# Ordering the in-place opening normalisation of FT on the vector engine against the scalar engine's scale-and-shift of the same tiles

A Trainium2 kernel in raw Bass, reviewed for correctness before it was run.

## The reference

~~~python
import jax, jax.numpy as jnp
from jax import lax
import numpy as np
import math
D_MODEL = 2048
BATCH = 1
SEQ = 256
DEPTH = 1
ROPE_THETA = 500000.0
NORM_EPS = 1e-6
BLOCK = 128
MAX_POS_OFFSET = 1024
MLA_HEADS = D_MODEL // 128
MLA_NOPE = 128
MLA_ROPE = 64
MLA_V = 128
MLA_QK = MLA_NOPE + MLA_ROPE
MLA_KV_RANK = D_MODEL // 4
MLA_WIDTH = MLA_HEADS * MLA_V
DIL_GROUPS = ((128, 1), (512, 4), (2048, 16))
DIL_N_GROUPS = 3
DIL_HEADS = D_MODEL // 256
DIL_HEAD_DIM = 128
DIL_ROT = DIL_HEAD_DIM // 4
DIL_WIDTH = DIL_HEADS * DIL_HEAD_DIM
DIL_QKV = 3 * DIL_N_GROUPS * DIL_WIDTH
IN_SIZES = (MLA_HEADS * MLA_QK, MLA_KV_RANK + MLA_ROPE, MLA_WIDTH, DIL_QKV, DIL_WIDTH, D_MODEL, D_MODEL)
IN_SPLITS = (3072, 3648, 5696, 14912, 15936, 17984)
IN_TOTAL = 20032
def rms_norm(x, g):
    xf = x.astype(jnp.float32)
    y = xf * lax.rsqrt(jnp.mean(jnp.square(xf), axis=-1, keepdims=True) + NORM_EPS)
    return (y * g.astype(jnp.float32)).astype(x.dtype)
def rotary(x, positions):
    r = x.shape[-1]
    inv_freq = 1.0 / (ROPE_THETA ** (jnp.arange(0, r, 2, dtype=jnp.float32) / r))
    ang = positions.astype(jnp.float32)[:, :, None, None] * inv_freq
    cos, sin = jnp.cos(ang), jnp.sin(ang)
    xf = x.astype(jnp.float32)
    x1, x2 = xf[..., : r // 2], xf[..., r // 2:]
    return jnp.concatenate([x1 * cos - x2 * sin, x2 * cos + x1 * sin], axis=-1).astype(x.dtype)
def partial_rotary(x, positions):
    return jnp.concatenate([rotary(x[..., :DIL_ROT], positions), x[..., DIL_ROT:]], axis=-1)
def causal_dense_attention(q, k, v):
    B, S, H, Dk = q.shape
    n_blk = S // BLOCK
    scale = Dk ** -0.5
    qb = jnp.moveaxis(q.reshape(B, n_blk, BLOCK, H, Dk), 1, 0)
    k_pos = jnp.arange(S)
    def one_block(args):
        q_blk, blk = args
        s = jnp.einsum('bqhd,bkhd->bhqk', q_blk, k, preferred_element_type=jnp.float32) * scale
        q_pos = blk * BLOCK + jnp.arange(BLOCK)
        s = jnp.where(k_pos[None, :] <= q_pos[:, None], s, -jnp.inf)
        p = jax.nn.softmax(s, axis=-1)
        return jnp.einsum('bhqk,bkhd->bqhd', p.astype(v.dtype), v)
    out = lax.map(one_block, (qb, jnp.arange(n_blk)))
    return jnp.moveaxis(out, 0, 1).reshape(B, S, H, v.shape[-1])
def dilated_group_attention(q, k, v, window, dilation):
    B, S, H, D = q.shape
    n_steps = window // dilation
    span = dilation * BLOCK
    s_pad = -(-S // span) * span
    n_blk = s_pad // span
    def to_blocks(t):
        t = jnp.pad(t, ((0, 0), (0, s_pad - S), (0, 0), (0, 0)))
        t = jnp.swapaxes(t.reshape(B, s_pad // dilation, dilation, H, D), 1, 2)
        return t.reshape(B, dilation, n_blk, BLOCK, H, D)
    def with_prev(t):
        prev = jnp.pad(t[:, :, :-1], ((0, 0), (0, 0), (1, 0), (0, 0), (0, 0), (0, 0)))
        return jnp.concatenate([prev, t], axis=3)
    qb = to_blocks(q)
    kb = with_prev(to_blocks(k))
    vb = with_prev(to_blocks(v))
    s = jnp.einsum('brnqhd,brnkhd->brnhqk', qb, kb, preferred_element_type=jnp.float32) * (D ** -0.5)
    q_idx = BLOCK + jnp.arange(BLOCK)[:, None]
    k_idx = jnp.arange(2 * BLOCK)[None, :]
    rel = q_idx - k_idx
    band = (rel >= 0) & (rel <= n_steps)
    has_prev = (jnp.arange(n_blk) > 0)[:, None, None] | (k_idx >= BLOCK)[None]
    valid = band[None] & has_prev
    s = jnp.where(valid[None, None, :, None], s, -jnp.inf)
    m = jnp.max(s, axis=-1, keepdims=True)
    e = jnp.exp(s - m)
    l = jnp.sum(e, axis=-1, keepdims=True)
    o = jnp.einsum('brnhqk,brnkhd->brnqhd', (e / l).astype(v.dtype), vb)
    lse = jnp.swapaxes((m + jnp.log(l))[..., 0], 3, 4)
    def from_blocks(t):
        t = t.reshape((B, dilation, s_pad // dilation) + t.shape[4:])
        t = jnp.swapaxes(t, 1, 2)
        return t.reshape((B, s_pad) + t.shape[3:])[:, :S]
    return from_blocks(o), from_blocks(lse)
def mla_branch(q_all, kv_a, positions, g_kv, w_kv_b):
    B, S, _ = q_all.shape
    q = q_all.reshape(B, S, MLA_HEADS, MLA_QK)
    q = jnp.concatenate([q[..., :MLA_NOPE], rotary(q[..., MLA_NOPE:], positions)], axis=-1)
    c_kv = rms_norm(kv_a[..., :MLA_KV_RANK], g_kv)
    k_pe = rotary(kv_a[..., MLA_KV_RANK:][:, :, None, :], positions)
    kv = jnp.einsum('bsr,rhe->bshe', c_kv, w_kv_b.reshape(MLA_KV_RANK, MLA_HEADS, MLA_NOPE + MLA_V))
    k = jnp.concatenate([kv[..., :MLA_NOPE], jnp.broadcast_to(k_pe, (B, S, MLA_HEADS, MLA_ROPE))], axis=-1)
    v = kv[..., MLA_NOPE:]
    return causal_dense_attention(q, k, v).reshape(B, S, MLA_WIDTH)
def dilated_branch(qkv, positions):
    B, S, _ = qkv.shape
    qkv = qkv.reshape(B, S, 3, DIL_N_GROUPS * DIL_HEADS, DIL_HEAD_DIM)
    q = partial_rotary(qkv[:, :, 0], positions).reshape(B, S, DIL_N_GROUPS, DIL_HEADS, DIL_HEAD_DIM)
    k = partial_rotary(qkv[:, :, 1], positions).reshape(B, S, DIL_N_GROUPS, DIL_HEADS, DIL_HEAD_DIM)
    v = qkv[:, :, 2].reshape(B, S, DIL_N_GROUPS, DIL_HEADS, DIL_HEAD_DIM)
    outs, lses = [], []
    for g, (window, dilation) in enumerate(DIL_GROUPS):
        o, lse = dilated_group_attention(q[:, :, g], k[:, :, g], v[:, :, g], window, dilation)
        outs.append(o)
        lses.append(lse)
    wts = jax.nn.softmax(jnp.stack(lses, axis=0), axis=0)
    o = jnp.sum(wts[..., None] * jnp.stack(outs, axis=0).astype(jnp.float32), axis=0)
    return o.astype(qkv.dtype).reshape(B, S, DIL_WIDTH)
def first_inputs(seed: int = 0) -> dict:
    key = jax.random.key(seed)
    ks = jax.random.split(key, 16)
    def nrm(k, shape, fan_in):
        return jax.random.normal(k, shape, jnp.float32) * (fan_in ** -0.5)
    x = jax.random.normal(ks[0], (BATCH, SEQ, D_MODEL), jnp.float32)
    c = jax.random.normal(ks[1], (BATCH, D_MODEL), jnp.float32)
    offset = jax.random.randint(ks[2], (BATCH, 1), 0, MAX_POS_OFFSET, dtype=jnp.int32)
    positions = jnp.arange(SEQ, dtype=jnp.int32)[None, :] + offset
    w_ada = nrm(ks[3], (DEPTH, D_MODEL, 3 * D_MODEL), D_MODEL)
    b_ada = 0.02 * jax.random.normal(ks[4], (DEPTH, 3 * D_MODEL), jnp.float32)
    g_pre = 1.0 + 0.02 * jax.random.normal(ks[5], (DEPTH, D_MODEL), jnp.float32)
    g_post = 1.0 + 0.02 * jax.random.normal(ks[6], (DEPTH, D_MODEL), jnp.float32)
    w_in = nrm(ks[7], (DEPTH, D_MODEL, IN_TOTAL), D_MODEL)
    g_kv = 1.0 + 0.02 * jax.random.normal(ks[8], (DEPTH, MLA_KV_RANK), jnp.float32)
    w_kv_b = nrm(ks[9], (DEPTH, MLA_KV_RANK, MLA_HEADS * (MLA_NOPE + MLA_V)), MLA_KV_RANK)
    w_mla_proj = nrm(ks[10], (DEPTH, MLA_WIDTH, D_MODEL), MLA_WIDTH)
    w_dil_proj = nrm(ks[11], (DEPTH, DIL_WIDTH, D_MODEL), DIL_WIDTH)
    w_o = nrm(ks[12], (DEPTH, D_MODEL, D_MODEL), D_MODEL)
    return {'x': x, 'c': c, 'positions': positions, 'w_ada': w_ada, 'b_ada': b_ada,
            'g_pre': g_pre, 'g_post': g_post, 'w_in': w_in, 'g_kv': g_kv, 'w_kv_b': w_kv_b,
            'w_mla_proj': w_mla_proj, 'w_dil_proj': w_dil_proj, 'w_o': w_o}
def first_block(x, c, positions, w_ada, b_ada, g_pre, g_post, w_in, g_kv, w_kv_b,
              w_mla_proj, w_dil_proj, w_o):
    for layer in range(DEPTH):
        mod = jnp.einsum('bd,de->be', jax.nn.silu(c), w_ada[layer]) + b_ada[layer]
        shift, scale, gate = jnp.split(mod, 3, axis=-1)
        h = rms_norm(x, g_pre[layer]) * (1.0 + scale[:, None, :]) + shift[:, None, :]
        proj = jnp.einsum('bsd,de->bse', h, w_in[layer])
        q_mla, kv_a, z_mla, qkv_dil, z_dil, gl_mla, gl_dil = jnp.split(proj, IN_SPLITS, axis=-1)
        a = mla_branch(q_mla, kv_a, positions, g_kv[layer], w_kv_b[layer]) * jax.nn.silu(z_mla)
        y_mla = jnp.einsum('bse,ed->bsd', a, w_mla_proj[layer])
        bb = dilated_branch(qkv_dil, positions) * jax.nn.silu(z_dil)
        y_dil = jnp.einsum('bse,ed->bsd', bb, w_dil_proj[layer])
        merged = jax.nn.sigmoid(gl_mla) * y_mla + jax.nn.sigmoid(gl_dil) * y_dil
        out = jnp.einsum('bsd,de->bse', merged, w_o[layer])
        x = x + gate[:, None, :] * rms_norm(out, g_post[layer])
    return x
DEPTH_2 = 2
N_A_LAYERS = DEPTH_2 // 2
N_B_LAYERS = DEPTH_2 - N_A_LAYERS
HEAD_DIM = 128
N_HEADS = D_MODEL // HEAD_DIM
N_KV_A = 4
GROUP_A = N_HEADS // N_KV_A
IDX_HEADS = 16
IDX_DIM = 64
INDEX_TOPK = 256
PLE_DIM = 256
ROPE_THETA_2 = 10000.0
A_BLOCK = 64
B_BLOCK = 128
LN_EPS = 1e-5
DN_ALPHA = (2 * DEPTH_2) ** 0.25
DN_BETA = (8 * DEPTH_2) ** -0.25
ATTN_W = N_HEADS * HEAD_DIM
KV_W_A = N_KV_A * HEAD_DIM
A_SPLITS = (ATTN_W, KV_W_A, KV_W_A, ATTN_W, IDX_HEADS * IDX_DIM, IDX_HEADS, IDX_DIM)
A_IN_WIDTH = sum(A_SPLITS)
NEG_BIG = -1e30
def _split(h, sizes):
    idx, acc = [], 0
    for s in sizes[:-1]:
        acc += s
        idx.append(acc)
    return jnp.split(h, idx, axis=-1)
def _layer_norm(x, g, b):
    xf = x.astype(jnp.float32)
    mu = jnp.mean(xf, axis=-1, keepdims=True)
    var = jnp.mean(jnp.square(xf - mu), axis=-1, keepdims=True)
    y = (xf - mu) * lax.rsqrt(var + LN_EPS) * g.astype(jnp.float32) + b.astype(jnp.float32)
    return y.astype(x.dtype)
def _rope(x, pos):
    half = x.shape[-1] // 2
    inv = ROPE_THETA_2 ** (-jnp.arange(half, dtype=jnp.float32) / half)
    ang = pos.astype(jnp.float32)[..., None] * inv
    cos = jnp.cos(ang)[:, :, None, :]
    sin = jnp.sin(ang)[:, :, None, :]
    xf = x.astype(jnp.float32)
    x1, x2 = xf[..., :half], xf[..., half:]
    return jnp.concatenate([x1 * cos - x2 * sin, x2 * cos + x1 * sin], axis=-1).astype(x.dtype)
def _to_blocks(a, blk):
    b, s = a.shape[0], a.shape[1]
    return a.reshape(b, s // blk, blk, *a.shape[2:]).swapaxes(0, 1)
def _dsa_mixer(x, pos, w_in, w_out):
    B, S, _ = x.shape
    h = x @ w_in
    q, k, v, g, qi, wi, ki = _split(h, A_SPLITS)
    q = _rope(q.reshape(B, S, N_HEADS, HEAD_DIM), pos)
    k = _rope(k.reshape(B, S, N_KV_A, HEAD_DIM), pos)
    v = v.reshape(B, S, N_KV_A, HEAD_DIM)
    qi = _rope(qi.reshape(B, S, IDX_HEADS, IDX_DIM), pos)
    ki = _rope(ki.reshape(B, S, 1, IDX_DIM), pos)[:, :, 0]
    wi = wi.astype(jnp.float32) * (IDX_HEADS ** -0.5 * IDX_DIM ** -0.5)
    k_top = min(INDEX_TOPK, S // 4)
    n_blk = S // A_BLOCK
    key_pos = jnp.arange(S)
    scale = HEAD_DIM ** -0.5
    def block(args):
        i, qb, qib, wib = args
        t = i * A_BLOCK + jnp.arange(A_BLOCK)
        dots = jnp.einsum('bqhd,bsd->bqhs', qib, ki, preferred_element_type=jnp.float32)
        score = jnp.einsum('bqhs,bqh->bqs', jax.nn.relu(dots), wib)
        causal = key_pos[None, :] <= t[:, None]
        score = jnp.where(causal[None], score, NEG_BIG)
        _, sel = lax.top_k(score, k_top)
        valid = sel <= t[None, :, None]
        ks = jax.vmap(lambda kb, ib: kb[ib])(k, sel)
        vs = jax.vmap(lambda vb, ib: vb[ib])(v, sel)
        qg = qb.reshape(B, A_BLOCK, N_KV_A, GROUP_A, HEAD_DIM)
        s = jnp.einsum('bqgrd,bqkgd->bqgrk', qg, ks, preferred_element_type=jnp.float32) * scale
        s = jnp.where(valid[:, :, None, None, :], s, -jnp.inf)
        pr = jax.nn.softmax(s, axis=-1).astype(vs.dtype)
        o = jnp.einsum('bqgrk,bqkgd->bqgrd', pr, vs)
        return o.reshape(B, A_BLOCK, ATTN_W)
    o = lax.map(block, (jnp.arange(n_blk), _to_blocks(q, A_BLOCK),
                        _to_blocks(qi, A_BLOCK), _to_blocks(wi, A_BLOCK)))
    o = o.swapaxes(0, 1).reshape(B, S, ATTN_W)
    return (o * jax.nn.silu(g)) @ w_out
def _stick_breaking_mixer(x, k, v, w_q, w_out):
    B, S, _ = x.shape
    q, g = _split(x @ w_q, (ATTN_W, ATTN_W))
    q = q.reshape(B, S, N_HEADS, HEAD_DIM)
    n_blk = S // B_BLOCK
    key_pos = jnp.arange(S)
    scale = HEAD_DIM ** -0.5
    def block(args):
        i, qb = args
        t = i * B_BLOCK + jnp.arange(B_BLOCK)
        z = jnp.einsum('bqhd,bshd->bhqs', qb, k, preferred_element_type=jnp.float32) * scale
        strict = (key_pos[None, :] < t[:, None])[None, None]
        log_keep = jnp.where(strict, jax.nn.log_sigmoid(-z), 0.0)
        between = lax.cumsum(log_keep, axis=3, reverse=True) - log_keep
        a = jnp.where(strict, jnp.exp(jax.nn.log_sigmoid(z) + between), 0.0)
        o = jnp.einsum('bhqs,bshd->bqhd', a.astype(v.dtype), v)
        return o.reshape(B, B_BLOCK, ATTN_W)
    o = lax.map(block, (jnp.arange(n_blk), _to_blocks(q, B_BLOCK)))
    o = o.swapaxes(0, 1).reshape(B, S, ATTN_W)
    return (o * jax.nn.silu(g)) @ w_out
def second_inputs(seed: int = 0) -> dict:
    key = jax.random.key(seed)
    ks = jax.random.split(key, 14)
    f32 = jnp.float32
    d_in = D_MODEL ** -0.5
    x = jax.random.normal(ks[0], (BATCH, SEQ, D_MODEL), f32)
    p = jax.random.normal(ks[1], (DEPTH_2, BATCH, SEQ, PLE_DIM), f32)
    offs = jax.random.randint(ks[2], (BATCH, 1), 0, 4096, dtype=jnp.int32)
    positions = (offs + jnp.arange(SEQ, dtype=jnp.int32)[None, :]).astype(jnp.int32)
    w_in_a = jax.random.normal(ks[3], (N_A_LAYERS, D_MODEL, A_IN_WIDTH), f32) * d_in
    w_out_a = jax.random.normal(ks[4], (N_A_LAYERS, ATTN_W, D_MODEL), f32) * (ATTN_W ** -0.5 * DN_BETA)
    w_q_b = jax.random.normal(ks[5], (N_B_LAYERS, D_MODEL, 2 * ATTN_W), f32) * d_in
    w_kv_b = jax.random.normal(ks[6], (D_MODEL, 2 * ATTN_W), f32) * d_in
    w_out_b = jax.random.normal(ks[7], (N_B_LAYERS, ATTN_W, D_MODEL), f32) * (ATTN_W ** -0.5 * DN_BETA)
    ln_g = 1.0 + 0.02 * jax.random.normal(ks[8], (DEPTH_2, D_MODEL), f32)
    ln_b = 0.02 * jax.random.normal(ks[9], (DEPTH_2, D_MODEL), f32)
    w_ple = jax.random.normal(ks[10], (DEPTH_2, PLE_DIM, D_MODEL), f32) * PLE_DIM ** -0.5
    w_ple_gate = jax.random.normal(ks[11], (DEPTH_2, D_MODEL, D_MODEL), f32) * d_in
    return {"x": x, "p": p, "positions": positions,
            "w_in_a": w_in_a, "w_out_a": w_out_a,
            "w_q_b": w_q_b, "w_kv_b": w_kv_b, "w_out_b": w_out_b,
            "ln_g": ln_g, "ln_b": ln_b, "w_ple": w_ple, "w_ple_gate": w_ple_gate}
def second_block(x, p, positions, w_in_a, w_out_a, w_q_b, w_kv_b, w_out_b,
              ln_g, ln_b, w_ple, w_ple_gate):
    B, S, _ = x.shape
    k_b = None
    v_b = None
    for i in range(DEPTH_2):
        if i < N_A_LAYERS:
            y = _dsa_mixer(x, positions, w_in_a[i], w_out_a[i])
        else:
            j = i - N_A_LAYERS
            y = _stick_breaking_mixer(x, k_b, v_b, w_q_b[j], w_out_b[j])
        x = _layer_norm(DN_ALPHA * x + y, ln_g[i], ln_b[i])
        x = x + (p[i] @ w_ple[i]) * jax.nn.sigmoid(x @ w_ple_gate[i])
        if i == N_A_LAYERS - 1:
            kb, vb = _split(x @ w_kv_b, (ATTN_W, ATTN_W))
            k_b = kb.reshape(B, S, N_HEADS, HEAD_DIM)
            v_b = vb.reshape(B, S, N_HEADS, HEAD_DIM)
    return x
def setup_inputs(seed=0):
    out = dict(first_inputs(seed))
    for name, value in second_inputs(seed + 1).items():
        if name != "x":
            out[name + "_2"] = value
    return out
def reference(
    x, c, positions, w_ada, b_ada, g_pre, g_post, w_in, g_kv, w_kv_b, w_mla_proj, w_dil_proj,
    w_o, p_2, positions_2, w_in_a_2, w_out_a_2, w_q_b_2, w_kv_b_2, w_out_b_2, ln_g_2, ln_b_2,
    w_ple_2, w_ple_gate_2,
):
    x = first_block(
        x, c, positions, w_ada, b_ada, g_pre, g_post, w_in, g_kv, w_kv_b, w_mla_proj,
        w_dil_proj, w_o,
    )
    return second_block(
        x, p_2, positions_2, w_in_a_2, w_out_a_2, w_q_b_2, w_kv_b_2, w_out_b_2, ln_g_2, ln_b_2,
        w_ple_2, w_ple_gate_2,
    )
_drawn_inputs = setup_inputs
def setup_inputs(seed=0):
    import zlib
    import numpy as np
    out = dict(_drawn_inputs(seed))
    spreads = {}
    factors = {'g_pre': 4.191, 'g_post': 5.315, 'g_kv': 8.0}
    for name, (base, spread) in spreads.items():
        noise = np.random.default_rng([zlib.crc32(name.encode()), seed]).standard_normal(out[name].shape)
        drawn = base * np.exp(spread * noise) if base else spread * noise
        out[name] = __import__('jax').numpy.asarray(drawn.astype(out[name].dtype))
    for name, factor in factors.items():
        out[name] = (out[name] * factor).astype(out[name].dtype)
    return out
~~~

## The kernel before

This version failed with a data race:

~~~text
RaceCondition: Single-core race (core 0)
READ(FT_62) without proper synchronization with prior op WRITE(FT_62) which is Activation instruction #12, but this READ is only synchronized with Activation instructions through #11.
Prior Instruction I-12683 : ACT Activation wait:S[modulated]>=2 out=[dt.float32@FT_62_set:[[4096, 128], [1, 256]]] in=[dt.float32@FT_62_set:[[4096, 128], [1, 256]], dt.float32@dil_71_set+7712:[[9216, 128], [1, 1]], dt.float32@small_68_set+40:[[64, 128], [1, 1]], 0] func=ActivationFunctionType.Identity  update:S[h_ready]++1
Current Instruction I-16224 : DVE TensorTensor wait:S[vector_step]>=1 out=[dt.float32@FT_62_set:[[4096, 128], [1, 256]]] in=[dt.float32@FT_62_set:[[4096, 128], [1, 256]], dt.float32@dil_71_set+6656:[[9216, 128], [1, 256]]] op=AluOpType.mult 
~~~

Parts that the change does not touch are left out, as marked.

~~~python
from contextlib import ExitStack
from collections import deque
import numpy as np
import concourse.bass as bass
from concourse import mybir
F32 = mybir.dt.float32
F32R = mybir.dt.float32r
I32 = mybir.dt.int32
ALU = mybir.AluOpType
ACT = mybir.ActivationFunctionType
AX = mybir.AxisListType.X
T = 256
D = 2048
KT = D // 128
NEG = -1e30
EPS = 1e-6
LN_EPS = 1e-5
ALPHA = 4 ** 0.25
INV_2PI = float(np.float32(1.0 / (2.0 * np.pi)))
MAGIC = 12582912.0
PI_A = 6.28125
PI_B = float(np.float32(np.round((2.0 * np.pi - PI_A) * 2.0 ** 22) / 2.0 ** 22))
PI_C = float(np.float32(2.0 * np.pi - PI_A - PI_B))
NRAW = 5
NADA = 4
NSPL = 3
AHEAD = NSPL - 1
R_MLA = (0, 32)
R_DIL = (32, 16)
R_A = (48, 64)
R_IDX = (112, 32)
NFREQ = 144
def inverse_frequencies():
# ... lines 34 to 37 left out
    def second(half):
        e = -np.arange(half, dtype=f) / f(half)
        return np.power(f(10000.0), e).astype(f)
    return np.concatenate([first(64), first(32), second(64), second(32)])[None, :].astype(f)
def mask_table():
    q = np.arange(T)[:, None]
    k = np.arange(T)[None, :]
    rel = q - k
    causal = rel >= 0
# ... lines 47 to 51 left out
STARTED = (2, 0, 3, 1, 4, 5, 6, 7, 8, 9, GATE0)
RESIDENT = (0, 1)
PARTIAL = (9, 2, 3, 4, 5, GATE0, 6, 7, 8)
OPENING = 4
OPEN_SLOTS = (*((n, 0) for n in STARTED), (0, 2), (1, 2), (2, 2), (3, 2),
# ... lines 57 to 59 left out
SEGMENTS = {n: ((0, 2), (2, 8), (8, 12)) for n in PARTIAL}
SPARED = (3, 4, 6)
WHOLE = frozenset([*range(OPENING), 6, 9, 12, 15, 18, 21, 27, 33, 39, 45])
SOURCES = {"w_in": ("w_in", 0), "w_ada": ("w_ada", 0), "w_kv_b": ("w_kv_b", 0), "w_mla": ("w_mla_proj", 0),
           "w_dil": ("w_dil_proj", 0), "w_o": ("w_o", 0), "w_a": ("w_in_a_2", 0), "w_oa": ("w_out_a_2", 0),
           "w_qb": ("w_q_b_2", 0), "w_kvb": ("w_kv_b_2", None), "w_ob": ("w_out_b_2", 0),
           "w_ple0": ("w_ple_2", 0), "w_ple1": ("w_ple_2", 1), "w_pg0": ("w_ple_gate_2", 0),
           "w_pg1": ("w_ple_gate_2", 1)}
# ... lines 68 to 135 left out
def packed_weights(inputs):
    parts = []
    for kind, w, c0, cols, k in weight_plan():
        name, layer = SOURCES[w]
        a = np.asarray(inputs[name])
        a = a if layer is None else a[layer]
        if kind == "ada":
            parts.append(a[:, c0:c0 + 128].T.reshape(-1))
# ... lines 144 to 147 left out
BEHIND = {
# ... lines 149 to 187 left out
AFTER = {
    9: "open.1 rst.1", 13: "open.2", 17: "open.3", 20: "rst.2", 22: "late.0", 24: "rot.0", 30: "rst.3", 40: "open.4",
    42: "open.5", 46: "open.6", 48: "rot.1", 50: "rot.2", 52: "rot.3", 54: "rot.4", 64: "open.7",
    66: "p1.0", 304: "p2.0", 345: "r1.0", 346: "r1.1", 347: "r1.2", 348: "r1.3",
# ... lines 192 to 198 left out
def job_kinds():
    kind = {"dil0": "dil", "dil1": "dil", "lat": "lat", "kpe": "kpe", "sd": "silu", "sm": "silu", "gg": "gg",
            "key": "key", "topk": "topk", "ka": "qk", "xr3": "xr", "open": "open", "late": "late", "rot": "rot", "rst": "rst",
            "p1": "p1", "p2": "p2", "p3": "p3", "rms": "rms", "ln": "ln", "lb": "lb", "pl": "pl"}
    for n in range(4):
# ... lines 204 to 211 left out
KIND = job_kinds()
# ... lines 213 to 347 left out
NAT_RUNS = frozenset([f"d{u}{x}{g}" for u in range(2) for x in "qk" for g in range(3)] + ["kv0", "ka"]
# ... lines 349 to 351 left out
class Order:
# ... lines 353 to 372 left out
    def raw_homes(self):
        held, taken = {}, {"w": 0, "ada": 0}
        self.home, self.before, self.nth = [], [], []
        for n, block in enumerate(self.plan):
# ... lines 377 to 381 left out
            else:
                b = taken["w"] % NRAW
                taken["w"] += 1
            prev, count = held.get(b, (None, 0))
            self.home.append(b)
            self.before.append(prev)
# ... lines 388 to 425 left out
    def counts(self):
# ... lines 427 to 430 left out
        for kind, a, b in self.walk:
            if kind == "slot":
# ... lines 433 to 438 left out
                if self.slots[a][1] + 2 == self.runs[name][3]:
                    count["half"] += 1
                    self.half[name] = count["half"]
                    if name in NAT_RUNS:
                        self.nat[name] = (len(self.seen_nat) + 1) % 2
                        self.nat_before[name] = self.seen_nat[-2] if len(self.seen_nat) > 1 else None
                        self.seen_nat.append(name)
            elif kind == "piece":
# ... lines 447 to 454 left out
def first_and_second_block(nc, i, out):
# ... lines 456 to 462 left out
    def sem(name):
        return ctx.enter_context(nc.semaphore(name))
    def sb(name, where, shape, dt=F32):
        return nc.alloc_sbuf_tensor_at(name, shape, dt, offset=where)
    P = [ctx.enter_context(nc.psum_tensor(f"G{n}", [128, 512], F32)) for n in range(4)]
    P += [ctx.enter_context(nc.psum_tensor(f"A{n}", [128, 512], F32)) for n in range(4)]
# ... lines 469 to 471 left out
    XH = sb("XH", 53376, [128, KT, T], F32R)
    XL = sb("XL", 69760, [128, KT, T], F32R)
    FT = sb("FT", 86144, [128, KT, T])
# ... lines 475 to 490 left out
    cs = dil[:, 4096:6144]
    rst = dil[:, 6656:6912]
    ang = dil[:, 6912:7200].rearrange("p (h f) -> p h f", h=2)
    turns = dil[:, 7200:7488].rearrange("p (h f) -> p h f", h=2)
# ... lines 495 to 499 left out
    BH = sb("BH", 157312, [128, 8, T], F32R)
    BL = sb("BL", 165504, [128, 8, T], F32R)
# ... lines 502 to 514 left out
    CH = sb("CH", 210688, [128, 4, T], F32R)
    CL = sb("CL", 214784, [128, 4, T], F32R)
# ... lines 517 to 519 left out
    GL = [dil[:, 4096 * n:4096 * n + 4096].rearrange("p (q n) -> p q n", q=2) for n in range(2)]
    Xn = sb("Xn", 173696, [128, 2, D])
    GG = sb("GG", 190080, [128, D])
# ... lines 523 to 525 left out
    sq = sb("sq", 218752, [128, 512])
    rc = [sb(f"rc{n}", 202368 + 2048 * n, [128, 512]) for n in range(2)]
    rd = [sb(f"rd{n}", 206464 + 2048 * n, [128, 512]) for n in range(2)]
    CP = sb("CP", 210560, [128, 3072])
    st2 = sb("st2", 222848, [128, 96])
    pen = sb("pen", 223232, [128, 384])
    kTa = dil[:, 0:1024].rearrange("p (h t) -> p h t", h=4)
    Va = dil[:, 1024:2048].rearrange("p (q n) -> p q n", q=2)
    qTa = dil[:, 2048:3072].rearrange("p (h t) -> p h t", h=4)
    Gd = [dil[:, 3072 + 1024 * n:4096 + 1024 * n].rearrange("p (q n) -> p q n", q=2) for n in range(2)]
    S2 = dil[:, 5120:6656]
    E2 = dil[:, 6656:8192]
    C2 = CP[:, 0:1536]
    PT2 = CP[:, 1536:3072]
    LB = CP[:, 0:D]
    PL = CP[:, D:3072].rearrange("p (q n) -> p q n", q=2)
    LG = GG
    score_sum = C2[:, 0:512].rearrange("p (q t) -> p q t", q=2)
    kzi = C2[:, 512:1024].rearrange("p (q t) -> p q t", q=2)
    qiT = FT[:, 8:16, :]
    wi = st2[:, 32:64].rearrange("p (h n) -> p h n", h=2)
    m8 = st2[:, 64:80].rearrange("p (h n) -> p h n", h=2)
    strict = masks[:, 1, :]
    ln_stats = small[:, 0:48].rearrange("p (h c s) -> p h c s", h=2, c=4)
    ln_mean = small[:, 48:52].rearrange("p (h s) -> p h s", h=2)
    raw_landed = [sem(f"raw_landed{n}") for n in range(NRAW + NADA + OPENING)]
    c_landed, cols_landed, inv_landed, pos_landed = sem("c_landed"), sem("cols_landed"), sem("inv_landed"), sem("pos_landed")
    x_landed = [sem(f"x_landed{n}") for n in range(4)]
    csil_landed, ident_landed, mask_landed = sem("csil_landed"), sem("ident_landed"), sem("mask_landed")
    gk_landed, gp_landed, gb_landed, x2_landed, pT_landed = (sem(f"{n}_landed") for n in ("gk", "gp", "gb", "x2", "pT"))
    strict_landed, lg_landed, lb_landed, pl_landed = (sem(f"{n}_landed") for n in ("strict", "lg", "lb", "pl"))
    spilled = {(layer, c): sem(f"spilled{layer}{c}") for layer in range(2) for c in range(4)}
    out_landed = [sem(f"out_landed{n}") for n in range(4)]
    slot_done, half_done, side_full, squares_summed = (sem(n) for n in ("slot_done", "half_done", "side_full", "squares_summed"))
    moved = [sem(f"moved_G{n}") for n in range(4)] + [sem(f"moved_A{n}") for n in range(4)]
    hi_done, lo_done, modulated, gated = (sem(n) for n in ("hi_done", "lo_done", "modulated", "gated"))
    x_hi, x_lo, side_hi, rows_made, rows_gp = (sem(n) for n in ("x_hi", "x_lo", "side_hi", "rows_made", "rows_gp"))
    squared, sq_added, rst_root, h_ready = (
        sem(n) for n in ("squared", "sq_added", "rst_root", "h_ready"))
    csil_done, ang_done, ang_abs, ang_cos, tables = (sem(n) for n in ("csil_done", "ang_done", "ang_abs", "ang_cos", "tables"))
    ones_set, kz_set, kzi_set = sem("ones_set"), sem("kz_set"), sem("kzi_set")
    cos_done, roped, doubled, negmaxed, exped, silued, mv_copied = (
        sem(n) for n in ("cos_done", "roped", "doubled", "negmaxed", "exped", "silued", "mv_copied"))
    lat_squared, lat_sum, lat_root, lat_normed = (sem(n) for n in ("lat_squared", "lat_sum", "lat_root", "lat_normed"))
    row_squared, rms_sum, rms_root, ln_var, ln_root, ln_ready, row_scaled, gained = (
        sem(n) for n in ("row_squared", "rms_sum", "rms_root", "ln_var", "ln_root", "ln_ready", "row_scaled", "gained"))
    log_made, decayed, ranked, penned = (sem(n) for n in ("log_made", "decayed", "ranked", "penned"))
    ple_added, vector_step, scalar_step = sem("ple_added"), sem("vector_step"), sem("scalar_step")
    def operand(name):
        return {"X": (XH, XL), "C": (CH, CL), "B": (BH, BL), "P": (None, None)}[runs[name][1]]
    def whole_operand(name):
        return pT[:, 2 * int(name[2]):2 * int(name[2]) + 2, :] if name[:2] == "pe" else FT
    def heads4(b, hf):
        return b[:, hf, :].rearrange("p (h d) -> p h d", h=4)
    def score_place(qb, h):
        if qb == 0:
            return A0, h * 128, h * 128
        return (A1, A3)[h // 2], (h % 2) * 256, 512 + h * 256
    def head_tiles(S):
        return [S[:, score_place(qb, h)[2] + 128 * kb:score_place(qb, h)[2] + 128 * kb + 128]
                for qb in range(2) for h in range(4) for kb in range(qb + 1)]
    def transposed(job):
        if job[0] == "d":
            return (dqT, dkT)[job[2] == "k"][:, int(job[3])].rearrange("p h t -> p (h t)")
        if job[0] == "m":
            p = int(job[3])
            return (mqT[:, 3 * p:3 * p + 3, :] if job[2] == "q" else mkT[:, 2 * p:2 * p + 2, :]).rearrange("p h t -> p (h t)")
        if job[0:2] == "qi":
            c = int(job[2])
            return qiT[:, 3 * c:3 * c + (3, 3, 2)[c], :].rearrange("p h t -> p (h t)")
        return (qTa if job[1] == "q" else kTa)[:, :, :].rearrange("p h t -> p (h t)")
    def rope_parts(job):
        kind = KIND[job]
        if job == "kpe":
            return [(kpe[:, hf, 0:64].rearrange("p (h d) -> p h d", h=1), 0,
                     kpe[:, hf, 128:192].rearrange("p (h d) -> p h d", h=1), 1, R_MLA) for hf in range(2)]
# ... lines 602 to 614 left out
    def rope_views(job, hf):
# ... lines 616 to 621 left out
        tb = (rd if late else rb)[hf][:, 0:width].rearrange("p (h s r) -> p h s r", h=heads, s=2)
        c = cosT[:, hf, f0:f0 + r][:, None, None, :].to_broadcast([128, heads, 2, r])
        s = sinT[:, hf, f0:f0 + r][:, None, :].to_broadcast([128, heads, r])
        return x, ta, tb, c, s, dst.rearrange("p h (s r) -> p h s r", s=2)
    def shift_no(k):
# ... lines 627 to 647 left out
    def tensor_program():
# ... lines 649 to 655 left out
        def open_products():
            for kk in range(2):
                pe.wait_ge(h_ready, kk + 1)
                for x, n in enumerate(STARTED[:OPENING]):
                    name = slots[x][0]
# ... lines 661 to 665 left out
                    for hf in range(2):
                        ins = pe.matmul(P[use[name][hf][0]][:, :], FT[:, kk, hf * 128:(hf + 1) * 128],
                                        raw[o.home[o.blocks[x]]][:, kk * 512:(kk + 1) * 512],
                                        start=(kk == 0), stop=(kk == 1 and n not in RESIDENT))
# ... lines 670 to 694 left out
        def first_phase_ready(s, name, k):
            if s in o.whole:
                pe.wait_ge(h_ready, k + 2)
            else:
                pe.wait_ge(x_lo, k // 2 + 1)
# ... lines 700 to 934 left out
            elif kind == "xr":
                c = int(job[2])
                pe.wait_ge(ple_added, 2 * c + 2)
                srcs = [Xn[:, hf, (4 * c + k) * 128:(4 * c + k + 1) * 128] for k in range(4) for hf in range(2)]
                for n, f in enumerate(fill[(job, step)]):
                    transposes(f, srcs[4 * n:4 * n + 4])
            elif kind == "p1":
                pe.wait_ge(ident_landed, 16)
        first_rows()
        for n in range(2):
            pe.wait_ge(sq_added, n + 1)
            for k in range(4):
                ins = pe.matmul(P[3][:, 0:T], ones[:, :], sqx[:, 8 * n + k, :], start=(n + k == 0), stop=(n + k == 4))
        ins.then_inc(squares_summed, 1)
        for _ in range(12):
            pe.matmul(P[2][:, 0:T], ones[:, :], sqx[:, 0, :], start=True, stop=True)
        open_products()
        for kind, a, b in o.walk:
            if kind == "slot" and a >= OPENING:
                slot(a)
            elif kind == "piece":
                piece(a, b)
    def scalar_program():
        ac = nc.scalar
        step_no = [0]
        def own(ins):
            ins.then_inc(scalar_step, 1)
            step_no[0] += 1
            return step_no[0]
        def squares(n):
            ac.wait_ge(x_landed[n], 16)
            s4 = slice(4 * n, 4 * n + 4)
            ac.activation(sqx[:, s4, :], FT[:, s4, :], ACT.Square).then_inc(squared, 1)
        def silu_of_c(n):
            ac.wait_ge(side_full, n + 1)
            ac.activation(cs[:, 512 * n:512 * n + 512], P[A0 + n][:, :], ACT.Silu).then_inc(moved[A0 + n], 1)
        def tile_rows(k):
            ac.wait_ge(modulated, shift_no(k))
            ac.activation(FT[:, k, :], FT[:, k, :], ACT.Identity, bias=mods[:, k:k + 1],
                          scale=small[:, 40 + k:41 + k]).then_inc(h_ready, 1)
        def pair_rows(j):
            ac.wait_ge(h_ready, 2 * j + 2)
            ac.activation(XH[:, 2 * j:2 * j + 2, :], FT[:, 2 * j:2 * j + 2, :], ACT.Copy).then_inc(x_hi, 1)
        def take(n):
            if plan[n][0] != "w":
                return
            r, cols = o.rank[o.slot_of[n]], plan[n][3]
            ac.wait_ge(raw_landed[o.home[n]], 16 * o.nth[n])
            if r >= NSPL:
                ac.wait_ge(slot_done, o.user[r - NSPL] + 1)
            ac.activation(whi[r % NSPL][:, 0:2 * cols], raw[o.home[n]][:, 0:2 * cols], ACT.Copy).then_inc(hi_done, 1)
        def product_done(name, hf):
            if hf == 0:
                ac.wait_ge(half_done, o.half[name])
            else:
                ac.wait_ge(slot_done, last_slot(name) + 1)
        def nat_room(name):
            prev = o.nat_before[name]
            if prev is None:
                return
            kind = KIND.get(prev)
            if prev[:2] == "pe":
                ac.wait_ge(spilled[(int(prev[2]), int(prev[3]))], 16)
            elif prev == "kv0":
                ac.wait_ge(side_full, fill[("lat", 2)][1][2])
            elif prev == "qi2":
                ac.wait_ge(side_full, fill[("key", 2)][0][2])
            elif kind == "mk":
                ac.wait_ge(side_full, fill[(prev, 0)][0][2])
                ac.wait_ge(mv_copied, after[(prev, 0, "mv_copied")])
            else:
                ac.wait_ge(side_full, fill[(prev, 0 if kind == "copy" else 1)][1][2])
        def gate_room(name):
            if name == "m1z":
                bank, nth, _ = fill[("dil0", 22)][0]
# ... lines 1010 to 1104 left out
        def heads_moved(job, step, tile0):
            bank, nth, no = fill[(job, step)][0]
            ac.wait_ge(side_full, no)
            ac.activation(FT[:, tile0:tile0 + 2, :], P[bank][:, :].rearrange("p (h n) -> p h n", h=2),
                          ACT.Copy).then_inc(moved[bank], 1)
        def exponentials(job, step):
# ... lines 1111 to 1164 left out
        def head_tiles_split(job, j):
# ... lines 1166 to 1170 left out
            ac.wait_ge(moved[f[0]], f[1])
            ac.activation(XH[:, 2 * j:2 * j + 2, :], FT[:, 2 * j:2 * j + 2, :], ACT.Copy).then_inc(x_hi, 1)
        def latent(step):
            b = nat[o.nat["kv0"]]
# ... lines 1175 to 1186 left out
        def rotary(step):
            if step == 0:
                ac.dma_start(inv, i["inv_freq"].to_broadcast([128, NFREQ])).then_inc(inv_landed, 16)
                for n in range(4):
                    p = i[("positions", "positions_2")[n // 2]]
# ... lines 1192 to 1201 left out
        def piece(job, step):
# ... lines 1203 to 1228 left out
            elif kind == "xr":
                c = int(job[2])
                turned_rows(job, step, FT[:, 4 * c:4 * c + 4, :].rearrange("p k t -> p (k t)"))
            elif kind == "lat":
                latent(step)
# ... lines 1234 to 1276 left out
        ac.wait_ge(moved[3], 1)
        ac.activation(rst, rst, ACT.Sqrt).then_inc(rst_root, 1)
        tile_rows(0)
        tile_rows(1)
# ... lines 1281 to 1288 left out
    def vector_program():
# ... lines 1290 to 1295 left out
        def take(n):
# ... lines 1297 to 1304 left out
            if kind == "ada":
                f = c0 // 128
                if o.ordinal[n] == 1:
                    ve.wait_ge(cols_landed, 16)
                    ve.wait_ge(moved[A3], 1)
                if f < 2:
                    scale_of(f, 1, o.ordinal[n] - 1)
                elif f < 16 and f % 2:
                    scale_of(f - 1, 2, o.ordinal[n] - 1)
                b = raw[o.home[n]][:, :]
                ve.tensor_tensor_reduce(b, b, cs, 1.0, cols_[:, f:f + 1], ALU.mult, ALU.add,
                                        mods[:, f:f + 1]).then_inc(modulated, 1)
                return
            dst = accg[:, c0 - 4096:c0 - 4096 + 512]
            for kk in range(2):
                b = raw[o.home[n]][:, 512 * kk:512 * kk + 512]
                cc = csil[:, k + kk:k + kk + 1]
                if k + kk == 0:
                    if c0 == 4096:
                        ve.wait_ge(csil_done, 1)
                        for bank, nth, _ in fill[("mla3", 7)]:
                            ve.wait_ge(moved[bank], nth)
                    t = own(ve.tensor_scalar(dst, b, cc, None, ALU.mult))
                else:
                    if kk:
                        ve.wait_ge(vector_step, t)
                    else:
                        ve.wait_ge(gated, o.ordinal[n] - 1)
                    ins = ve.scalar_tensor_tensor(out=dst, in0=b, scalar=cc, in1=dst, op0=ALU.mult, op1=ALU.add)
                    if kk:
                        ins.then_inc(gated, 1)
                    else:
                        t = own(ins)
        def scale_of(k, n, no):
            ve.wait_ge(modulated, no)
            ve.scalar_tensor_tensor(out=small[:, 40 + k:40 + k + n], in0=mods[:, 16 + k:16 + k + n], scalar=1.0,
                                    in1=cols_[:, 32 + k:32 + k + n], op0=ALU.add, op1=ALU.mult)
        def normed(k, n):
            return ve.tensor_tensor(FT[:, k:k + n, :], FT[:, k:k + n, :],
                                    rst[:, None, :].to_broadcast([128, n, T]), ALU.mult)
        def pair_rows(j):
            ve.wait_ge(x_hi, j + 1)
            ve.tensor_tensor(XL[:, 2 * j:2 * j + 2, :], FT[:, 2 * j:2 * j + 2, :],
                             XH[:, 2 * j:2 * j + 2, :].bitcast(F32), ALU.subtract).then_inc(x_lo, 1)
        def product_done(name, hf):
            if hf == 0:
                ve.wait_ge(half_done, o.half[name])
            else:
                ve.wait_ge(slot_done, last_slot(name) + 1)
        def nat_room(name):
            prev = o.nat_before[name]
            if prev == "kv0":
                ve.wait_ge(side_full, fill[("lat", 2)][1][2])
            elif prev is not None:
                ve.wait_ge(side_full, fill[(prev, 1)][1][2])
        def move_part(name):
            g, n = int(name[1]), int(name[3:])
            if g == 0 or (g == 2 and n in spare):
                return
            e = part[PARTIAL.index(n)]
            for hf in range(2):
                bank, nth = use[f"p{g - 1}_{n}"][hf]
                ve.wait_ge(moved[bank], nth)
                product_done(name, hf)
                bank = use[name][hf][0]
                ve.tensor_tensor(e[:, hf, :], P[bank][:, :], e[:, hf, :], ALU.add).then_inc(moved[bank], 1)
        def move_with_part(name, dst, n):
            for hf in range(2):
                bank, nth = use[f"p{1 if n in spare else 2}_{n}"][hf]
                ve.wait_ge(moved[bank], nth)
                product_done(name, hf)
                bank = use[name][hf][0]
                ins = ve.tensor_tensor(dst[:, hf, :], P[bank][:, :], part[PARTIAL.index(n)][:, hf, :], ALU.add)
                if n in spare:
                    bank, nth = use[f"p2_{n}"][hf]
                    ve.wait_ge(moved[bank], nth)
                    ve.wait_ge(vector_step, own(ins))
# ... lines 1382 to 1482 left out
        def heads_moved(job, step, tile0):
            bank, nth, no = fill[(job, step)][1]
            ve.wait_ge(side_full, no)
            ve.tensor_copy(FT[:, tile0 + 2:tile0 + 4, :],
                           P[bank][:, :].rearrange("p (h n) -> p h n", h=2)).then_inc(moved[bank], 1)
        def attention(job, step):
            n, S, PT, st, scale = att_kind(job)
            if step == 1:
                if job == "att0":
                    ve.wait_ge(penned, 2)
                for qb in range(2):
# ... lines 1494 to 1504 left out
                    ve.wait_ge(moved[f[0]], f[1])
                    ve.tensor_scalar(st[:, 8 + 4 * qb:12 + 4 * qb], st[:, 4 * qb:4 * qb + 4], -scale, None,
                                     ALU.mult).then_inc(negmaxed, 1)
            elif step == 3:
# ... lines 1509 to 1531 left out
        def dilated(job, step):
            h, x = step // 6, step % 6
            u = int(job[3])
            if x == 1:
# ... lines 1536 to 1546 left out
                ve.wait_ge(vector_step, t)
                ve.tensor_scalar(st1[:, 8:10], st1[:, 0:2], -(128 ** -0.5), None, ALU.mult).then_inc(negmaxed, 1)
            elif x == 2:
                ve.wait_ge(exped, after[(job, step, "exped")])
# ... lines 1551 to 1572 left out
        def stick(job, step):
            c = int(job[2])
            if step == 1:
                if c == 0:
                    ve.wait_ge(strict_landed, 16)
                for f, so, nh, nk, m0 in zip(fill[(job, 0)], (0, 512, 1024), (4, 2, 2), (128, 256, 256), (0, 128, 128)):
                    ve.wait_ge(side_full, f[2])
                    ve.scalar_tensor_tensor(
                        out=S2[:, so:so + 512].rearrange("p (h n) -> p h n", h=nh),
                        in0=P[f[0]][:, :].rearrange("p (h n) -> p h n", h=nh), scalar=128 ** -0.5,
                        in1=strict[:, m0:m0 + nk][:, None, :].to_broadcast([128, nh, nk]),
                        op0=ALU.mult, op1=ALU.add).then_inc(moved[f[0]], 1)
            elif step in (4, 5, 6):
# ... lines 1586 to 1611 left out
        def index_rows(step):
# ... lines 1613 to 1615 left out
            if fill[("topk", step)]:
# ... lines 1617 to 1620 left out
                for x in range(512 // nk):
                    h = g + x
                    src = S2[:, 512 * m + x * nk:512 * m + (x + 1) * nk]
                    if h == 0:
                        ins = ve.tensor_scalar(w, src, wi[:, qb, 0:1], None, ALU.mult)
                    else:
                        ve.wait_ge(*sum_at)
# ... lines 1628 to 1674 left out
        def doubled_rows(job, step):
            b = kpe if job == "kpe" else nat[o.nat["qi2"]]
            x = 128 if job == "kpe" else 384
            if step == 0 and job == "key":
                for hf in range(2):
                    bank, nth = use["qi2"][hf]
                    ve.wait_ge(moved[bank], nth)
                    ve.tensor_scalar(wi[:, hf, :], b[:, hf, 256:272], 1.0 / 32.0, None, ALU.mult)
            if step == 0:
                rope(job)
# ... lines 1685 to 1700 left out
        def rotary(step):
            flat = "p h f -> p (h f)"
            af, kf = ang.rearrange(flat), turns.rearrange(flat)
            if step == 1:
# ... lines 1705 to 1708 left out
                for hf in range(2):
                    ve.tensor_scalar(ang[:, hf, 0:48], inv[:, 0:48], posf[:, hf:hf + 1], None, ALU.mult)
                    t = own(ve.tensor_scalar(ang[:, hf, 48:], inv[:, 48:], posf[:, 2 + hf:3 + hf], None, ALU.mult))
                ve.wait_ge(vector_step, t)
                t = own(ve.tensor_scalar(turns, ang, INV_2PI, MAGIC, ALU.mult, ALU.add))
                ve.wait_ge(vector_step, t)
                recip_step["rot"] = own(ve.tensor_scalar(turns, turns, MAGIC, None, ALU.subtract))
            elif step == 2:
                t = recip_step["rot"]
# ... lines 1718 to 1747 left out
            d = Xn[:, hf, s]
            return own(ve.scalar_tensor_tensor(out=d, in0=d, scalar=ln_mean[:, hf, 0:1], in1=LG[:, s],
                                               op0=ALU.subtract, op1=ALU.mult))
        def layer_norm(layer):
            ve.wait_ge(vector_step, stats_step[0])
            for hf in range(2):
                t = own(ve.bn_aggr(out=small[:, 48 + 2 * hf:50 + 2 * hf], in_=small[:, 24 * hf:24 * hf + 24]))
            ve.wait_ge(vector_step, t)
            ve.tensor_scalar(small[:, 52:54], ln_mean[:, :, 1], LN_EPS, None, ALU.add).then_inc(ln_var, 1)
            ve.wait_ge(lg_landed, 16 * (layer + 1))
            ve.wait_ge(lb_landed, 16 * (layer + 1))
            for hf in range(2):
                early[hf] = centred(0, hf)
            ve.wait_ge(ln_root, layer + 1)
            t = own(ve.reciprocal(small[:, 56:58], small[:, 54:56]))
            ve.wait_ge(vector_step, t)
            ve.scalar_tensor_tensor(out=small[:, 58:60], in0=ln_mean[:, :, 0], scalar=-1.0, in1=small[:, 56:58],
                                    op0=ALU.mult, op1=ALU.mult).then_inc(ln_ready, 1)
        def new_rows(job, c):
            s = slice(512 * c, 512 * c + 512)
            if job == "np0":
                for hf in range(2):
                    ins = ve.scalar_tensor_tensor(out=Xn[:, hf, s], in0=GL[1][:, hf, s], scalar=small[:, 18 + hf:19 + hf],
                                                  in1=Xn[:, hf, s], op0=ALU.mult, op1=ALU.add)
                ins.then_inc(rows_made, 1)
                return
            for hf in (1, 0) if c == 0 else (0,):
                ve.wait_ge(vector_step, early[hf] if c == 0 else centred(c, hf))
                d = Xn[:, hf, s]
                ins = ve.scalar_tensor_tensor(out=d, in0=d, scalar=small[:, 56 + hf:57 + hf], in1=LB[:, s],
                                              op0=ALU.mult, op1=ALU.add)
            ins.then_inc(rows_made, 1)
        def piece(job, step):
            kind = KIND[job]
            if kind == "open":
                pair_rows(step)
            elif kind == "rst":
                normed(4 * step, 4)
            elif kind in ("qk", "mq", "qi"):
                if step == 0:
                    rope(job)
                elif job != "qi2":
                    turned_rows(job, step, transposed(job))
            elif kind == "copy":
                turned_rows(job, step, transposed(job))
            elif kind in ("kpe", "key"):
                doubled_rows(job, step)
            elif kind == "att":
                attention(job, step)
            elif kind == "st":
                stick(job, step)
            elif kind == "dil":
                dilated(job, step)
            elif kind == "topk":
                index_rows(step)
            elif kind in ("mx", "nx"):
                new_tiles(job, step)
            elif kind == "np":
                new_rows(job, step)
            elif kind == "row":
                ve.wait_ge(x_hi, after[(job, step, "x_hi")])
                ve.tensor_tensor(XL[:, 2 * step:2 * step + 2, :], FT[:, 2 * step:2 * step + 2, :],
                                 XH[:, 2 * step:2 * step + 2, :].bitcast(F32), ALU.subtract).then_inc(x_lo, 1)
            elif kind == "xr":
                c = int(job[2])
                turned_rows(job, step, FT[:, 4 * c:4 * c + 4, :].rearrange("p k t -> p (k t)"))
            elif kind == "lat":
                latent(step)
            elif kind == "rot":
                rotary(step)
            elif kind == "gg":
                gate_rows(step)
            elif kind == "rms":
                post_norm()
            elif kind == "ln":
                layer_norm(step)
        recip_step, gg_step, stats_step, early = {}, [], [0], [0, 0]
        sum_at = [vector_step, 0]
        for n in range(2):
            ve.wait_ge(squared, 2 * n + 2)
            ve.tensor_tensor(sqx[:, 8 * n:8 * n + 4, :], sqx[:, 8 * n:8 * n + 4, :], sqx[:, 8 * n + 4:8 * n + 8, :],
                             ALU.add).then_inc(sq_added, 1)
        take(0)
        ve.wait_ge(squares_summed, 1)
        ve.tensor_scalar(rst, P[3][:, 0:T], 1.0 / D, EPS, ALU.mult, ALU.add).then_inc(moved[3], 1)
        take(1)
        ve.wait_ge(rst_root, 1)
        t = own(ve.reciprocal(rst, rst))
        ve.wait_ge(vector_step, t)
        normed(0, 1)
        normed(1, 1)
        normed(2, 2)
        for n in range(OPENING, o.blocks[OPENING - 1]):
            if plan[n][0] == "ada":
                take(n)
        pair_rows(0)
        for kind, a, b in o.walk:
            if kind == "take":
                take(a)
            elif kind == "move":
                move(a)
            elif kind == "piece":
                piece(a, b)
    def gpsimd_program():
        gp = nc.gpsimd
        def rope(job):
            no = after[(job, 0, "roped")]
            for hf in range(2):
                x, ta, tb, c, s, y = rope_views(job, hf)
                bank, nth = use[row_source(job)][hf]
                gp.wait_ge(moved[bank], nth)
                if no == 2 and hf == 0:
                    gp.wait_ge(tables, 1)
                if no > 2:
                    gp.wait_ge(roped, no - 3 + hf)
                gp.tensor_tensor(ta, x, c, ALU.mult).then_inc(cos_done, 1)
        def move(name):
            if name[:2] != "pe":
                return
            layer, c = int(name[2]), int(name[3])
            for bank, nth in use[name]:
                gp.wait_ge(moved[bank], nth)
            gp.dma_start(i["spill"][layer, c], nat[o.nat[name]][:, :, :]).then_inc(spilled[(layer, c)], 16)
        def piece(job, step):
            kind = KIND[job]
            if kind in ("qk", "mq", "qi", "kpe", "key"):
                if step == 0:
                    rope(job)
            elif kind == "mk":
# ... lines 1877 to 1888 left out
            elif kind == "p1":
                gp.wait_ge(slot_done, 66)
                gp.wait_ge(lo_done, o.rank[65] + 1)
                gp.wait_ge(modulated, sum(x[0] == "ada" for x in plan))
                gp.dma_start(gk, i["g_kv"][0:1, :].to_broadcast([128, 512])).then_inc(gk_landed, 16)
                gp.memset(kz[:, :, :], 0.0).then_inc(kz_set, 1)
            elif kind == "p2" and step == 0:
                for bank, nth, _ in fill[("mla3", 7)]:
                    gp.wait_ge(moved[bank], nth)
                gp.dma_start(GG[:, :], i["g_post"][0:1, :].to_broadcast([128, D])).then_inc(gp_landed, 16)
                gp.dma_start(gbb[:, :], i["b_ada"][0:1, 4096:6144].to_broadcast([128, D])).then_inc(gb_landed, 16)
            elif kind == "p2":
                gp.wait_ge(slot_done, last_slot("om3") + 1)
                gp.dma_start(Xn[:, :, :], i["x"][0].rearrange("(h p) n -> p h n", p=128)).then_inc(x2_landed, 16)
                gp.dma_start(pT[:, :, :], i["pT"]).then_inc(pT_landed, 16)
            elif kind == "p3":
                gp.wait_ge(rows_made, 8)
                gp.wait_ge(slot_done, last_slot("qi0") + 1)
                gp.dma_start(strict, i["masks"][:, 4, :]).then_inc(strict_landed, 16)
                gp.dma_start(LG[:, :], i["ln_g_2"][0:1, :].to_broadcast([128, D])).then_inc(lg_landed, 16)
                gp.memset(kzi, 0.0).then_inc(kzi_set, 1)
            elif kind == "lb":
                for f in fill[("st3", 11) if step else ("att3", 7)]:
                    gp.wait_ge(moved[f[0]], f[1])
                gp.dma_start(LB, i["ln_b_2"][step:step + 1, :].to_broadcast([128, D])).then_inc(lb_landed, 16)
            elif kind == "np" and job != "np0" and step:
                layer = int(job[2]) - 1
# ... lines 1916 to 1924 left out
                if step == 3 and layer == 0:
                    gp.wait_ge(rows_gp, 3)
                    gp.wait_ge(rows_made, after[("np1", 3, "rows_made")] + 4)
                    gp.dma_start(LG[:, :], i["ln_g_2"][1:2, :].to_broadcast([128, D])).then_inc(lg_landed, 16)
            elif kind == "pl":
                layer, c = step // 4, step % 4
# ... lines 1931 to 1940 left out
    def sync_program():
        sp = nc.sync
        def load(n):
            prev = o.before[n]
            if prev is not None:
                s = o.slot_of.get(prev)
                if plan[prev][0] == "ada":
# ... lines 1948 to 1961 left out
        for n in range(4):
            sp.dma_start(FT[:, 4 * n:4 * n + 4, :], i["xT"][:, 4 * n:4 * n + 4, :]).then_inc(x_landed[n], 16)
        for n in range(len(plan)):
            load(n)
# ... lines 1966 to 1975 left out
_INS = ["x", "c", "positions", "b_ada", "g_post", "g_kv", "positions_2", "ln_g_2", "ln_b_2"]
def kernel(**inputs):
# ... lines 1978 to 1992 left out
    for name, a in given.items():
        arrays[f"in_{name}"] = a
        aps[name] = nc.dram_tensor(f"in_{name}", a.shape, mybir.dt.from_np(a.dtype), kind="ExternalInput").ap()
    aps["spill"] = nc.dram_tensor("spill", (2, 4, 128, 2, 512), F32, kind="Internal").ap()
    out = nc.dram_tensor("out_0", (1, T, D), F32, kind="ExternalOutput").ap()
# ... lines 1998 to 2001 left out
~~~

## The change

The opening keeps the transposed input in FT. The vector engine multiplies each tile by the reciprocal root mean square, then the scalar engine applies the adaptive scale and shift in place and signals `h_ready`. The change adds a semaphore `normed`, which each vector multiply increments, and makes `tile_rows(k)` wait for the count that covers tile k. The vector helper is renamed `norm_rows` so that the name is free for the semaphore.

~~~diff
--- before.py
+++ after.py
@@ -559,10 +559,10 @@
     slot_done, half_done, side_full, squares_summed = (sem(n) for n in ("slot_done", "half_done", "side_full", "squares_summed"))
     moved = [sem(f"moved_G{n}") for n in range(4)] + [sem(f"moved_A{n}") for n in range(4)]
     hi_done, lo_done, modulated, gated = (sem(n) for n in ("hi_done", "lo_done", "modulated", "gated"))
     x_hi, x_lo, side_hi, rows_made, rows_gp = (sem(n) for n in ("x_hi", "x_lo", "side_hi", "rows_made", "rows_gp"))
-    squared, sq_added, rst_root, h_ready = (
-        sem(n) for n in ("squared", "sq_added", "rst_root", "h_ready"))
+    squared, sq_added, rst_root, normed, h_ready = (
+        sem(n) for n in ("squared", "sq_added", "rst_root", "normed", "h_ready"))
     csil_done, ang_done, ang_abs, ang_cos, tables = (sem(n) for n in ("csil_done", "ang_done", "ang_abs", "ang_cos", "tables"))
     ones_set, kz_set, kzi_set = sem("ones_set"), sem("kz_set"), sem("kzi_set")
     cos_done, roped, doubled, negmaxed, exped, silued, mv_copied = (
         sem(n) for n in ("cos_done", "roped", "doubled", "negmaxed", "exped", "silued", "mv_copied"))
@@ -968,8 +968,9 @@
         def silu_of_c(n):
             ac.wait_ge(side_full, n + 1)
             ac.activation(cs[:, 512 * n:512 * n + 512], P[A0 + n][:, :], ACT.Silu).then_inc(moved[A0 + n], 1)
         def tile_rows(k):
+            ac.wait_ge(normed, k + 1 if k < 2 else 3 + k // 4)
             ac.wait_ge(modulated, shift_no(k))
             ac.activation(FT[:, k, :], FT[:, k, :], ACT.Identity, bias=mods[:, k:k + 1],
                           scale=small[:, 40 + k:41 + k]).then_inc(h_ready, 1)
         def pair_rows(j):
@@ -1338,11 +1339,11 @@
         def scale_of(k, n, no):
             ve.wait_ge(modulated, no)
             ve.scalar_tensor_tensor(out=small[:, 40 + k:40 + k + n], in0=mods[:, 16 + k:16 + k + n], scalar=1.0,
                                     in1=cols_[:, 32 + k:32 + k + n], op0=ALU.add, op1=ALU.mult)
-        def normed(k, n):
-            return ve.tensor_tensor(FT[:, k:k + n, :], FT[:, k:k + n, :],
-                                    rst[:, None, :].to_broadcast([128, n, T]), ALU.mult)
+        def norm_rows(k, n):
+            ve.tensor_tensor(FT[:, k:k + n, :], FT[:, k:k + n, :],
+                             rst[:, None, :].to_broadcast([128, n, T]), ALU.mult).then_inc(normed, 1)
         def pair_rows(j):
             ve.wait_ge(x_hi, j + 1)
             ve.tensor_tensor(XL[:, 2 * j:2 * j + 2, :], FT[:, 2 * j:2 * j + 2, :],
                              XH[:, 2 * j:2 * j + 2, :].bitcast(F32), ALU.subtract).then_inc(x_lo, 1)
@@ -1781,9 +1782,9 @@
             kind = KIND[job]
             if kind == "open":
                 pair_rows(step)
             elif kind == "rst":
-                normed(4 * step, 4)
+                norm_rows(4 * step, 4)
             elif kind in ("qk", "mq", "qi"):
                 if step == 0:
                     rope(job)
                 elif job != "qi2":
@@ -1833,11 +1834,11 @@
         take(1)
         ve.wait_ge(rst_root, 1)
         t = own(ve.reciprocal(rst, rst))
         ve.wait_ge(vector_step, t)
-        normed(0, 1)
-        normed(1, 1)
-        normed(2, 2)
+        norm_rows(0, 1)
+        norm_rows(1, 1)
+        norm_rows(2, 2)
         for n in range(OPENING, o.blocks[OPENING - 1]):
             if plan[n][0] == "ada":
                 take(n)
         pair_rows(0)
~~~

## The check

The check is the build for the chip, then a run in the instruction-level simulator with its race detector on. The run must end, and the outputs must be finite and agree with the reference within bounds. The ways it can end:

A. it passes
B. a data race: two accesses to the same memory (SBUF, PSUM or DRAM) that nothing orders, a PSUM bank conflict among them
C. a semaphore race: a wait that different increments can meet, or an increment or clear that is not ordered with a wait and can change what the wait sees
D. deadlock or hang: instructions wait on each other for ever, whether the build finds the cycle, the simulator stops, or the run times out
E. NaN or inf turns up in an output or on the way
F. wrong values: finite, but they differ from the reference by more than the check allows
G. a read of memory that was never written or still holds another tile's data, or an access out of bounds
H. the build refuses the kernel: no space, an operand or instruction that the hardware rules do not allow, or a check of the builder such as low-precision accumulation
I. the chip stops the program with an error

## The review, before the run

**The reported race.** The ACT instruction is `tile_rows(0)`: its scale is at small+40 and it waits `modulated>=2`. The DVE instruction is the multiply of FT tile 0 by `rst`. In the old code `modulated` reaches 2 in `take(1)`, before the reciprocal, so ACT could overwrite the tile before DVE read it. The new first line of `tile_rows`, `ac.wait_ge(normed, k + 1 if k < 2 else 3 + k // 4)`, targets that pair.

**Counts.** The increments come in this DVE order:
- `norm_rows(0, 1)` gives 1, `norm_rows(1, 1)` gives 2 and `norm_rows(2, 2)` gives 3.
- `rst.1` covers tiles 4–7 and gives 4, `rst.2` covers 8–11 and gives 5, `rst.3` covers 12–15 and gives 6.

The waits are 1 and 2 for k = 0 and 1, 3 for k = 2–3, then 4, 5 and 6 for the three groups of four. All sixteen tiles match. Only DVE increments `normed`, always by one and in program order, so no wait can be met by the wrong increment.

**FT before the multiply.** ACT reads FT in `squares`, after `x_landed[n]`. DVE waits for `squared` to reach 4 before it sums the second half, so both the loads and ACT's reads precede any write by `norm_rows`. Safe.

**FT after it.** `tile_rows` increments `h_ready`. PE waits `h_ready, kk + 1` in the opening. ACT `pair_rows` waits `2 * j + 2`, and DVE `pair_rows` waits on `x_hi`. Safe.

**rst.** DVE writes it from P[3], ACT takes the root after `moved[3]`, and DVE waits `rst_root`. The reciprocal is then followed by `ve.wait_ge(vector_step, t)`. The later `rst` pieces read the finished value on the same engine. Safe.

**Scale and bias.** `scale_of` precedes the shift block's reduce on DVE, and that reduce increments `modulated`. The unchanged wait with `shift_no(k)` covers both operands, provided the hidden `shift_no` is right.

**Deadlock.** For k < 4 the three increments come before the loop of extra takes and before DVE's `pair_rows(0)`, and none of them depends on `tile_rows`. For later tiles, `rst.1` follows `open.1` after slot 9, while `open.2` is after slot 13. `rst.2` (20) precedes `open.4` (40), and `rst.3` (30) precedes `open.6` (46). If ACT's `open.j` handles tiles 2j and 2j+1, every producer is ahead in the common walk. DVE's `open.1` waits for `x_hi` 2, which needs only tiles 2 and 3, hence `normed` 3. ACT's `open` branch is not shown. A cycle would need it to start a group before the matching `rst`, which the spacing argues against.

**PSUM.** The P[3] sum starts at n = k = 0 and stops at n = 1, k = 3. DVE reads it before the reciprocal, so PE's first `h_ready` wait now also implies that read. The A banks are read by ACT's silu ahead of `tile_rows`. Safe.

**Names and build.** The semaphore is a closure name, and the DVE function that would have shadowed it is renamed, as are all its visible callers. The kernel declares about 105 semaphores, against the 256 per core that the Trainium skill's overview page gives, of which some are reserved. No shape, dtype or address changes.

**Numerics.** The order is x·rst, then (1+scale)·g as scale and shift as bias, as in the reference.

**Least trust.** The earlier run stopped at about the twelfth ACT instruction, so everything behind the opening has not been exercised by that run. The twelve extra matmuls that read `sqx[:, 0, :]` come after `squares_summed`. If `sqx`, whose address is hidden, shared space with XH or XL, a later `pair_rows` could race with them. Reuse of the opening's raw buffers cannot be seen either. Nothing visible shows such an overlap.

A 0.68, B 0.17, C 0.02, D 0.05, E 0.01, F 0.04, G 0.01, H 0.02, I 0.00

Forecast: A.

## The result

The version passed the check. It also gave the right result on a Trainium2 chip.

## Why

**The pair that raced.** In the earlier version the ACT queue ran `ac.activation(rst, rst, ACT.Sqrt).then_inc(rst_root, 1)` and went straight on to `tile_rows(0)`. Its only wait there was on `modulated`, printed as `modulated>=2`. Of the takes in DVE's code, only `take(0)` and `take(1)` stand ahead of the first multiply. Both come before `t = own(ve.reciprocal(rst, rst))`, so that count does not depend on the multiply. ACT could rewrite tile 0 while DVE was still taking the reciprocal, and the detector printed this pair on FT.

**What orders it now.** The multiply itself carries `.then_inc(normed, 1)`. ACT waits with `ac.wait_ge(normed, k + 1 if k < 2 else 3 + k // 4)` before `tile_rows` reads or writes the tile. One wait therefore orders DVE's read and DVE's write before ACT's read and ACT's write.

**Why the counts fit.** The calls for tiles 0, 1 and 2–3 leave the semaphore at 1, 2 and 3. `rst.1`, `rst.2` and `rst.3` each cover four tiles and leave it at 4, 5 and 6. The formula gives 1, 2, 3, 3, then 4, 5 and 6 for the three groups of four. Only DVE increments, in queue order, so a count of 4 cannot arrive before tiles 4–7 are done.

**Small slips, none of them run.**
- `2 + k // 4` for the later tiles would ask 3 of tile 4. `norm_rows(2, 2)` already meets that, so this wait would not order tile 4 behind `rst.1`.
- `k + 1` for every tile would ask 7 of tile 6. Six increments are all that can be counted, so ACT would wait for ever, at that tile if not before.
- Keeping the helper's name `normed` in `vector_program` would have hidden the semaphore there, and `then_inc` would have been handed a function.

**The other direction.** ACT's `squares` read FT first. DVE's loop with `ve.wait_ge(squared, 2 * n + 2)` ends at 4, before any multiply. After `tile_rows`, PE waits on `h_ready`. DVE's `pair_rows` waits on `x_hi`, whose ACT copy waited for `h_ready` to reach `2 * j + 2`.

**No cycle.** In DVE's order the three early multiplies precede `pair_rows(0)`, where DVE waits for ACT's `x_hi`. ACT's copy for pair 0 needs tiles 0 and 1, which need only counts 1 and 2. Further on, DVE's `open.2` waits for `x_hi`. The ACT copy behind it needs tiles 4 and 5, hence count 4, which `rst.1` supplies earlier in DVE's walk (`9: "open.1 rst.1", 13: "open.2"`). The run ended, so the left-out ACT branch for `open` fits this.

**Numbers.** Scaling by `rst` now always precedes the shift, as in the reference. Had DVE multiplied after ACT, the shift would have been scaled too. The input is standard normal over 2048 columns, so `rst` is within a few per cent of 1. That ordering alone would have changed the tile's values little (worked out by hand, not run), and whether the comparison of outputs would have caught it is not shown.

**Not settled.** The earlier report names tile 0 only. Whether the later groups were unordered in that version, or ordered by something in the lines left out, is not shown.

## On a chip

The recorded run on a Trainium2 chip gave the right result, but one right result does not prove ordering, and nothing shown says that the chip reports an SBUF race. For same-engine reads behind a write, the Trainium skill, "VectorE: DVE Perf Modes", reports stale reads on trn2 without a semaphore, and the code guards the reciprocal with `ve.wait_ge(vector_step, t)`.

## The review in hindsight

The forecast was right. The deciding step was the count table: increments at 1, 2, 3, 4, 5 and 6 set against waits for all sixteen tiles, with the remark that only DVE increments `normed`. Reading the walk entries then ruled out a cycle as far as the printed code allows.

One small flaw is under PSUM: "PE's first `h_ready` wait now also implies that read". The word "now" is wrong. In both versions `ac.wait_ge(moved[3], 1)` stands ahead of `tile_rows(0)` in ACT's queue, so `h_ready` already implied that DVE had read P[3].

The doubt about `sqx` sharing space with XH or XL could not be closed from the printed lines. The clean race check answers it: no such race was reported.

## What to carry to other kernels

When two engines update the same tile in place, the second needs a wait that cannot be met before the first one's instruction has completed, most plainly on a semaphore that this instruction itself increments; a wait on the other operands, here the modulation columns, need not order the tile, and for tile 0 its count was reached before the multiply. When the first engine works in groups of unequal size, write the count after each group beside the wait for each tile and check every row. Then check in the first engine's program order that each group comes before any point where it waits for work of the second engine that needs that group.
